# A change to a kernel

A Trainium2 kernel in raw Bass. Each change is traced through the code before it is run; then its result is given, and at the end why.

## The inputs

From the reference program:

~~~python
D_MODEL = 1024
BATCH = 1
SEQ = 1024
DEPTH = 1
DEC_BATCH = 8
DEC_SEQ = 8
PAST_LEN = 4096
PAGE_SIZE = 128
N_MEM = 256
D_CONV = 512
CONV_WIDTH = 31
N_HEADS = 8
HEAD_DIM = 64
D_ATT = N_HEADS * HEAD_DIM
N_IDX_HEADS = 8
IDX_DIM = 64
TOPK_MAX = 256
MEM_HEADS = 4
MEM_HEAD_DIM = 128
D_MEM = MEM_HEADS * MEM_HEAD_DIM
N_BRANCH = 3
D_FF = -(-8 * D_MODEL // (3 * 256)) * 256
Q_BLOCK = 128
EPS = 1e-6
NEG = -1e30
SPLITS = [2 * D_CONV, D_ATT, D_ATT, D_ATT, N_IDX_HEADS * IDX_DIM, IDX_DIM, N_IDX_HEADS, D_MEM, N_BRANCH * D_MODEL]
D_IN = sum(SPLITS)
kernel_name = 'hybrid_conv_dsa_mem_decoder_step'
_gather_rows = jax.vmap(lambda a, i: a[i])
_drawn_inputs = setup_inputs
def setup_inputs(seed: int = 0) -> dict:
    key = jax.random.key(seed)
    ks = jax.random.split(key, 32)
    f32 = jnp.float32
    n_pages = PAST_LEN // PAGE_SIZE
    n_used = DEC_BATCH * n_pages
    n_phys = n_used + max(1, n_used // 4)
    def nrm(k, shape, scale=1.0):
        return jax.random.normal(k, shape, f32) * scale
    def gain(k, shape):
        return 1.0 + 0.05 * jax.random.normal(k, shape, f32)
    page_table = jax.random.permutation(ks[0], n_phys)[:n_used].reshape(DEC_BATCH, n_pages).astype(jnp.int32)
    return {
        'x_prompt': nrm(ks[1], (BATCH, SEQ, D_MODEL)),
        'x_sample': nrm(ks[2], (DEC_BATCH, DEC_SEQ, D_MODEL)),
        'mem_prompt': nrm(ks[3], (BATCH, N_MEM, D_MODEL)),
        'cache_conv': nrm(ks[4], (DEPTH, DEC_BATCH, CONV_WIDTH - 1, D_CONV), 0.5),
        'cache_k': nrm(ks[5], (DEPTH, n_phys, PAGE_SIZE, N_HEADS, HEAD_DIM)),
        'cache_v': nrm(ks[6], (DEPTH, n_phys, PAGE_SIZE, N_HEADS, HEAD_DIM)),
        'cache_idx_k': nrm(ks[7], (DEPTH, n_phys, PAGE_SIZE, IDX_DIM)),
        'cache_mem_k': nrm(ks[8], (DEPTH, DEC_BATCH, N_MEM, MEM_HEADS, MEM_HEAD_DIM)),
        'cache_mem_v': nrm(ks[9], (DEPTH, DEC_BATCH, N_MEM, MEM_HEADS, MEM_HEAD_DIM)),
        'page_table': page_table,
        'g_mix': gain(ks[10], (DEPTH, D_MODEL)),
        'w_in': nrm(ks[11], (DEPTH, D_MODEL, D_IN), D_MODEL ** -0.5),
        'w_conv_dw': nrm(ks[12], (DEPTH, CONV_WIDTH, D_CONV), CONV_WIDTH ** -0.5),
        'b_conv_dw': nrm(ks[13], (DEPTH, D_CONV), 0.02),
        'g_conv_ln': gain(ks[14], (DEPTH, D_CONV)),
        'b_conv_ln': nrm(ks[15], (DEPTH, D_CONV), 0.02),
        'w_conv_out': nrm(ks[16], (DEPTH, D_CONV, D_MODEL), D_CONV ** -0.5),
        'w_att_out': nrm(ks[17], (DEPTH, D_ATT, D_MODEL), D_ATT ** -0.5),
        'g_mem': gain(ks[18], (DEPTH, D_MODEL)),
        'w_mem_kv': nrm(ks[19], (DEPTH, D_MODEL, 2 * D_MEM), D_MODEL ** -0.5),
        'w_mem_out': nrm(ks[20], (DEPTH, D_MEM, D_MODEL), D_MEM ** -0.5),
        'w_out': nrm(ks[21], (DEPTH, D_MODEL, D_MODEL), D_MODEL ** -0.5),
        'g_ffn': gain(ks[22], (DEPTH, D_MODEL)),
        'w_ffn_in': nrm(ks[23], (DEPTH, D_MODEL, 2 * D_FF), D_MODEL ** -0.5),
        'w_ffn_out': nrm(ks[24], (DEPTH, D_FF, D_MODEL), D_FF ** -0.5),
        'g_final': gain(ks[25], (D_MODEL,)),
    }
def setup_inputs(seed=0):
    import zlib
    import numpy as np
    out = dict(_drawn_inputs(seed))
    spreads = {}
    factors = {'b_conv_dw': 4.23, 'g_conv_ln': 2.88, 'b_conv_ln': 7.965}
    for name, (base, spread) in spreads.items():
        noise = np.random.default_rng([zlib.crc32(name.encode()), seed]).standard_normal(out[name].shape)
        drawn = base * np.exp(spread * noise) if base else spread * noise
        out[name] = __import__('jax').numpy.asarray(drawn.astype(out[name].dtype))
    for name, factor in factors.items():
        out[name] = (out[name] * factor).astype(out[name].dtype)
    return out
~~~

## The kernel

This version passes the check below. Parts that the changes do not touch are left out, as marked.

~~~python
from contextlib import ExitStack, contextmanager
import concourse.bass as bass
from concourse import mybir
F32 = mybir.dt.float32
F32R = mybir.dt.float32r
BF16 = mybir.dt.bfloat16
I32 = mybir.dt.int32
ALU = mybir.AluOpType
ACT = mybir.ActivationFunctionType
AX = mybir.AxisListType.X
P = 128
D = 1024
KD = D // P
NB3 = 3
SEQ = 1024
NSEQ, TDEC = 8, 8
NS = NSEQ * TDEC
NT = SEQ + NS
# ... lines 19 to 22 left out
DC, CW = 512, 31
KC = DC // P
HEADS, HD = 8, 64
DA = HEADS * HD
IDXD = 64
# ... lines 28 to 35 left out
EPS = 1e-6
# ... lines 37 to 39 left out
SPANS = [(0, 384), (384, 384), (768, 320)]
# ... lines 41 to 90 left out
class RmsNorm:
    def __init__(self, m, name, src, dst, gain, chunks, spans, sq, rstd, banks, src_ready=None):
        self.m, self.src, self.dst, self.gain, self.chunks, self.spans = m, src, dst, gain, chunks, spans
        self.sq, self.rstd, self.banks, self.src_ready = sq, rstd, banks, src_ready
        self.n = spans[-1][0] + spans[-1][1]
        self.squared = m.sem(name + "_squared")
        self.summed = m.sem(name + "_summed")
        self.inverted = m.sem(name + "_inverted")
        self.rooted = m.sem(name + "_rooted")
        self.chain = m.sem(name + "_chain")
        self.done = m.sem(name + "_done")
    def act(self, act):
        nc, n = self.m.nc, self.n
        for c in range(self.chunks):
            if c >= 2:
                act.wait_ge(self.summed, c - 1)
            nc.scalar.activation(self.sq[:, c % 2, 0:n], self.src[:, c, 0:n], ACT.Square).then_inc(self.squared, 1)
        act.wait_ge(self.inverted, 1)
        nc.scalar.activation(self.rstd[:, 0:n], self.rstd[:, 0:n], ACT.Sqrt).then_inc(self.rooted, 1)
    def pe(self, pe):
        nc = self.m.nc
        for c in range(self.chunks):
            pe.wait_ge(self.squared, c + 1)
            for s, (a, w) in enumerate(self.spans):
                mm = nc.tensor.matmul(self.banks[s][:, 0:w], self.m.ones[:, :], self.sq[:, c % 2, a:a + w],
                                      start=(c == 0), stop=(c == self.chunks - 1))
            mm.then_inc(self.summed, 1)
    def dve(self, dve):
        nc, n = self.m.nc, self.n
        dve.wait_ge(self.summed, self.chunks)
        for s, (a, w) in enumerate(self.spans):
            nc.vector.tensor_scalar(self.rstd[:, a:a + w], self.banks[s][:, 0:w], 1.0 / (self.chunks * P), EPS,
                                    ALU.mult, ALU.add).then_inc(self.chain, 1)
        dve.wait_ge(self.chain, len(self.spans))
        nc.vector.reciprocal(self.rstd[:, 0:n], self.rstd[:, 0:n]).then_inc(self.inverted, 1)
        dve.wait_ge(self.rooted, 1)
        for c in range(self.chunks):
            nc.vector.scalar_tensor_tensor(out=self.dst[:, c, 0:n], in0=self.src[:, c, 0:n],
                                           scalar=self.gain[:, c:c + 1], in1=self.rstd[:, 0:n],
                                           op0=ALU.mult, op1=ALU.mult).then_inc(self.done, 1)
        dve.wait_ge(self.done, self.chunks)
class Segment:
    def __init__(self, rounds, kc, slab, hi, lo, ready=(), token_major=False):
        self.rounds, self.kc, self.slab, self.hi, self.lo, self.ready = rounds, kc, slab, hi, lo, ready
        self.token_major = token_major
class SplitGemm:
    def __init__(self, m, ctx, name, segments, kc, side="left"):
        self.m, self.segments = m, segments
        def sb(n, dt):
            return ctx.enter_context(m.nc.sbuf_tensor(name + n, [P, 2, kc, P], dt, side=side))
# ... lines 141 to 144 left out
        self.emptied = [m.sem(f"{name}_emptied{s}") for s in range(2)]
# ... lines 146 to 152 left out
    def round_hi(self, act, g, r, r0, s):
        act.wait_ge(self.w_in[s], r * 16 + (r0 + 1) * 16)
        act.wait_ge(self.full[s], r * 3 + (3 * r0 + 3))
        self.m.nc.scalar.copy(self.w_hi[:, s, 0:g.kc, :], self.raw[:, s, 0:g.kc, :]).then_inc(self.hi_done, 1)
# ... lines 157 to 227 left out
def rounds(eng, start, end):
    if end - start == 1:
        yield start
    elif end > start:
        with eng.Fori(start, end) as i:
            yield i
# ... lines 234 to 312 left out
    def tensor_unit(self, pe, i, r, s):
        g, r0 = self.segments[i], self.first[i]
        pe.wait_ge(self.lo_done, r * 2 + (2 * r0 + s + 3))
        for n, (a, w) in enumerate(SPANS):
            pe.wait_ge(self.emptied[s], r * 3 + (3 * r0 + n + 1))
            self.product(g, s, n, a, w).then_inc(self.full[s], 1)
    def tensor_part(self, pe, i, r, s, n):
        g, r0 = self.segments[i], self.first[i]
        if n == 0:
            pe.wait_ge(self.lo_done, r * 2 + (2 * r0 + s + 3))
        pe.wait_ge(self.emptied[s], r * 3 + (3 * r0 + n + 1))
        self.product(g, s, n, *SPANS[n]).then_inc(self.full[s], 1)
# ... lines 325 to 338 left out
def stage_inputs(nc, m):
# ... lines 340 to 347 left out
    sums, rstd = m.room[:, small:small + nt], m.room[:, small + nt:small + 2 * nt]
# ... lines 349 to 351 left out
    with ExitStack() as ctx:
# ... lines 353 to 355 left out
        squared, s_mean, inverted, rooted = (m.sem("x_" + n) for n in ("squared", "mean", "inverted", "rooted"))
        weighted, normed, s_hi, s_lo = (m.sem("x_" + n) for n in ("weighted", "normed", "hi", "lo"))
        gemm = StepGemm(m, ctx, "idx", [Segment(2, KD, lambda r, s: wcols(m.w_in, r * (2 * P) + (O_QI + s * P), P),
                                                m.a_hi, m.a_lo),
                                        Segment(1, KD, lambda r, s: wcols(m.w_in, O_KI, P), m.a_hi, m.a_lo)], KD)
        s_rows, stored, s_twin = m.sem("idx_rows"), m.sem("idx_rows_stored"), m.sem("idx_keys_twice")
        with nc.Block() as block:
# ... lines 363 to 458 left out
            def _(act):
                def spill(n):
                    a, w = SPANS[n]
                    done = min(3 * (n + 1), nt)
# ... lines 463 to 546 left out
class Gather:
# ... lines 548 to 550 left out
    def __init__(self, nc, m, ctx):
        self.nc, self.m = nc, m
        def sb(name, shape, dt=F32):
            return ctx.enter_context(nc.sbuf_tensor(name, shape, dt, side="right"))
# ... lines 555 to 574 left out
        self.neg, self.weighed, self.inverted, self.normed = (m.sem("satt_" + n) for n in (
            "neg", "exp", "inverted", "normed"))
# ... lines 577 to 705 left out
    def dve_tick(self, dve, n):
# ... lines 707 to 722 left out
        if i >= 0 and at == 2 and i < NPAIR:
            dve.wait_ge(self.weighed, i + 1)
            nc.vector.reciprocal(self.total[:, :], self.total[:, :]).then_inc(self.inverted, 1)
            dve.wait_ge(self.inverted, i + 1)
# ... lines 727 to 765 left out
def gather_ticks():
    ticks, done = [], 0
# ... lines 768 to 773 left out
    for n in range(len(weight)):
        upto = start + (Gather.TICKS - start) * sum(weight[:n + 1]) // sum(weight)
        ticks.append(list(range(done, upto)))
        done = upto
    return ticks
def memory_attention(nc, m, mkvT, mkv, gather, ticks):
    NG = NSEQ // 4
    steps = QB + NSEQ + 2
    with ExitStack() as ctx:
# ... lines 783 to 789 left out
        total = ctx.enter_context(nc.sbuf_tensor("mem_total", [P, 2, 4], F32))
# ... lines 791 to 803 left out
        s_sneg, s_sexp, s_sinv, s_snorm = (m.sem("memc_" + n) for n in ("negmax", "exp", "inverted", "normed"))
# ... lines 805 to 920 left out
        def vector(dve):
            def invert(i):
                dve.wait_ge(s_exp, i + 1)
                nc.vector.reciprocal(total[:, i % 2, :], total[:, i % 2, :]).then_inc(s_inv, 1)
# ... lines 925 to 961 left out
            def sample_normalise(g):
                dve.wait_ge(s_sexp, g + 1)
                nc.vector.reciprocal(total[:, 0, g:g + 1], total[:, 0, g:g + 1]).then_inc(s_sinv, 1)
# ... lines 965 to 988 left out
        def scalar(act):
# ... lines 990 to 999 left out
            def normalise(i):
                act.wait_ge(s_inv, i + 1)
                for h in range(MH):
                    n = nc.scalar.activation(prob[:, i % 2, h, :], prob[:, i % 2, h, :], ACT.Copy,
                                             scale=total[:, i % 2, h:h + 1])
# ... lines 1005 to 1073 left out
def sample_taps(nc, m, dve, products, windowed, summed):
# ... lines 1075 to 1077 left out
    for t in range(TDEC):
        if t:
            dve.wait_ge(summed, t)
        nc.vector.tensor_tensor(window, m.us[:, :, :, t:t + CW], taps, ALU.mult).then_inc(windowed, 1)
        dve.wait_ge(windowed, t + 1)
        nc.vector.tensor_reduce(dst[:, :, :, t], window, AX, ALU.add).then_inc(summed, 1)
    dve.wait_ge(summed, TDEC)
    for c in range(KC):
        nc.vector.tensor_scalar(m.cT[:, c, SEQ:NT], m.cT[:, c, SEQ:NT], m.bdw_sb[:, c:c + 1], None, ALU.add
                                ).then_inc(summed, 1)
    dve.wait_ge(summed, TDEC + KC)
class NarrowGemm(StepGemm):
# ... lines 1090 to 1103 left out
    def banks_free(self, pe, u, n):
        other, rounds_done = 1 - u % 2, (u - 1) // 2 + 1
        pe.wait_ge(self.emptied[other], 3 * rounds_done + n + 1)
    def span(self, pe, u, n):
# ... lines 1108 to 1111 left out
        self.product(self.segments[i], s, n, *SPANS[n]).then_inc(self.full[s], 1)
# ... lines 1113 to 1123 left out
def first_products(nc, m, score, gemm):
# ... lines 1125 to 1129 left out
    GLU_UNITS, KEY_UNITS, V_UNIT, G_UNIT, NU = 2 * KC, DA // P, 2 * KC + DA // P, 2 * KC + 2 * DA // P, \
# ... lines 1131 to 1134 left out
    with ExitStack() as ctx:
        gate = ctx.enter_context(nc.sbuf_tensor("first_out", [P, 2, NT], F32))
# ... lines 1137 to 1147 left out
        gate_out = [m.sem(f"first_spilled{s}") for s in range(2)]
# ... lines 1149 to 1244 left out
        def tensor(pe):
# ... lines 1246 to 1274 left out
            def new_keys():
                pe.wait_ge(s_relu, NSTEP)
                pe.wait_ge(s_hev[1], NC2)
                for i in range(NPAIR):
                    mm = nc.tensor.matmul(m.B[4][:, i * NS:(i + 1) * NS], m.q_idx[:, i, :], m.kiT[:, SEQ:NT],
# ... lines 1280 to 1286 left out
            def row_turn(t):
                if t == 0:
                    pe.wait_ge(gemm.emptied[1], 3 + 3 * gemm.first[2])
                    pe.wait_ge(s_u, KC + 1)
                if t >= 2:
                    pe.wait_ge(s_re, t - 1)
                for c in range(4):
# ... lines 1294 to 1296 left out
                    elif t == QB + 1:
                        src, w = m.u[:, c, UL + SEQ - P:UL + SEQ], P
# ... lines 1299 to 1313 left out
            def value_rows(r):
                r0 = gemm.first[2] + r
                pe.wait_ge(gemm.lo_done, 2 * r0 + 4)
                for p in range(5):
                    if p < 3:
                        pe.wait_ge(gemm.emptied[1], 3 * r0 + 3)
# ... lines 1320 to 1329 left out
                for s in range(2):
                    nc.tensor.matmul(m.B[1][:, 256 + 2 * s:258 + 2 * s], m.ones[:, :], m.ones[:, 0:2], start=True, stop=True
# ... lines 1332 to 1340 left out
            def history(g):
                if g == 1:
                    pe.wait_ge(s_samp, 5)
                for c in range(KC):
# ... lines 1345 to 1347 left out
            def tap_weights():
                pe.wait_ge(h_in, 48)
                for c in range(KC):
# ... lines 1351 to 1354 left out
            for u in range(NU):
# ... lines 1356 to 1358 left out
                for n in range(3):
# ... lines 1360 to 1363 left out
                    elif n == 0 and u % 2 == 0:
# ... lines 1365 to 1373 left out
        def scalar(act):
            pages = [(PPC - 1, par) for par in range(2)]
            def place(u):
                if u < GLU_UNITS:
                    return lambda a, w: gate[:, u % 2, a:a + w]
                if u < V_UNIT:
                    return lambda a, w: m.kT[:, u - GLU_UNITS, a:a + w]
                return lambda a, w: gate[:, u % 2, a:a + w]
            def evac(u, n):
                i, r, s, r0 = gemm.unit(u)
                a, w = SPANS[n]
# ... lines 1385 to 1391 left out
                if n == 0 and u >= G_UNIT:
                    act.wait_ge(gate_out[s], 16 * (V_ROUNDS + (u - G_UNIT) // 2))
                gemm.wait_full(act, r, s, gemm.first[i], n)
                nc.scalar.activation(place(u)(a, w), m.B[n][:, 0:w], ACT.Sigmoid if sigmoid else ACT.Copy
                                     ).then_inc(gemm.emptied[s], 1)
                if n == 2 and u < GLU_UNITS and s == 1:
                    act.wait_ge(gemm.emptied[1], 3 * r0 + 6)
                    act.sem_inc(s_glu, 1)
                if n == 2 and u >= G_UNIT:
                    act.wait_ge(gemm.emptied[s], 3 * r0 + 6)
                    act.dma_start(m.gate_spill[:, u - G_UNIT:u - G_UNIT + 1, :], gate[:, s:s + 1, :]
                                  ).then_inc(gate_out[s], 16)
            def evac_values(r):
                if r == 0:
                    act.wait_ge(s_u, KC + 1)
                for s in range(2):
                    if r:
                        act.wait_ge(gate_out[s], 16 * r)
                    for n in range(2):
                        p = 2 * s + n
                        act.wait_ge(s_v, 5 * r + p + 1)
                        nc.scalar.copy(gate[:, s, n * 512:(n + 1) * 512], m.B[p % 3][:, :]).then_inc(s_ve, 1)
# ... lines 1414 to 1418 left out
                for s in range(2):
                    act.sem_inc(gemm.emptied[s], 3)
                    act.dma_start(m.o_vp.rearrange("(t p) n -> p t n", p=P)[:, 4 * s:4 * s + 4, r * 2 * P:(r + 1) * 2 * P],
                                  gate[:, s, 0:SEQ].rearrange("p (t n) -> p t n", n=2 * P)).then_inc(gate_out[s], 16)
# ... lines 1423 to 1426 left out
            def row_copy(t):
# ... lines 1428 to 1432 left out
                if t <= QB + 1:
                    act.wait_ge(s_re, t + 1)
                    if t <= QB:
                        a = TOKEN_TILES[t][0]
                        dst, src = m.o_kp[a:a + w, :] if a < SEQ else m.o_ks[:, :], row[0:w, :]
# ... lines 1438 to 1440 left out
            def step(n):
# ... lines 1442 to 1446 left out
                if 1 <= n <= NSTEP:
# ... lines 1448 to 1450 left out
                    nc.scalar.activation(relus[(n - 1) % NRELU], m.B[4][:, :], ACT.Relu, scale=IDXD ** -0.5
# ... lines 1452 to 1458 left out
                if n == LAST:
                    act.wait_ge(s_dots, NSTEP + 1)
                    act.wait_ge(s_ws, NSTEP)
                    nc.scalar.activation(relus[0][:, 0:NPAIR * NS], m.B[4][:, 0:NPAIR * NS], ACT.Relu,
                                         scale=IDXD ** -0.5).then_inc(s_relu, 1)
# ... lines 1464 to 1466 left out
            def tap_weights():
                act.wait_ge(s_t, 1)
                nc.scalar.copy(m.wdw[:, :, :], m.B[5][:, 0:KC * CW].rearrange("p (c k) -> p c k", c=KC)).then_inc(s_te, 1)
            def history(g):
                act.wait_ge(s_t, g + 2)
                for c in range(KC):
# ... lines 1473 to 1477 left out
            for u in range(NU):
# ... lines 1479 to 1481 left out
                for n in range(3):
# ... lines 1483 to 1486 left out
                    elif n == 0 and u % 2 == 0:
# ... lines 1488 to 1499 left out
            for s in range(2):
                act.wait_ge(gate_out[s], 16 * (V_ROUNDS + NG1 // 2))
            act.wait_ge(vs_out, 16)
        def vector(dve):
# ... lines 1504 to 1507 left out
            for par in range(2):
                for h in range(HEADS):
                    o = (h % 2) * 64
                    src = m.qi[o:o + 64, h // 2, SEQ:NT].rearrange("p (i a t) -> p i a t", a=2, t=TDEC)
# ... lines 1512 to 1569 left out
            dve.wait_ge(s_u, KC + 1)
            dve.wait_ge(s_zero, 1)
            conv_taps(nc, m, dve, early_tap, range(KC))
# ... lines 1573 to 1579 left out
def score_parts(nc, m, gemm):
# ... lines 1581 to 1586 left out
    with nc.sbuf_tensor("pidx_relu_out", [P, 2, SEQ], F32) as relu:
# ... lines 1588 to 1609 left out
        def scalar(act):
            for s in range(2):
                act.sem_inc(gemm.full[s], 3)
            for n, (b, h) in enumerate(steps):
# ... lines 1614 to 1619 left out
                nc.scalar.activation(relu[:, n % 2, 0:L], m.BB[:, 1024 * (n % 4):1024 * (n % 4) + L], ACT.Relu,
                                     scale=IDXD ** -0.5).then_inc(s_relu, 1)
# ... lines 1622 to 1670 left out
def second_products(nc, m, mkvT, mkv, gemm):
    with ExitStack() as ctx:
        gate = ctx.enter_context(nc.sbuf_tensor("second_out", [P, 2, NT], F32))
        gate_out = [m.sem(f"second_spilled{s}") for s in range(2)]
        hi, lo = m.a_hi, m.a_lo
        NG2 = (NB3 * KD - NG1) // 2
        F, seg = gemm.first[4:], gemm.segments[4:]
        R0, NU = F[0], 2 * F[-1]
        NR = F[-1] - R0
# ... lines 1680 to 1689 stand in the diff
        cnt, other, flip, noflip, offset, limit, need = (one(n, F32) for n in (
            "count", "other_half", "flip", "noflip", "offset", "limit", "need"))
        isneg, bound, cand, keep = (one(n, I32) for n in ("isneg", "bound", "cand", "keep"))
        order = m.room[:, R_B:R_B + SW]
        above = m.room[:, R_C:R_C + SW // 2].bitcast(BF16)
# ... lines 1695 to 1708 left out
        memx = mkv
        memT = memx.rearrange("p t (k n) -> p k t n", k=KD)
        mem_rstd = ctx.enter_context(nc.sbuf_tensor("mem_root", [P, 2], F32))[:, :]
        mem_in, mem_turned, mem_ev = m.sem("mem_in"), m.sem("mem_turned"), m.sem("mem_evac")
        mem_sq, mem_inv, mem_root, mem_chain, mem_done = (m.sem("memnorm_" + n) for n in (
            "squared", "inverted", "rooted", "chain", "done"))
        NSLAB = 5
        slabs = [ctx.enter_context(nc.sbuf_tensor("memkv_w", [P, KD, P], F32))[:, :, :], gemm.raw[:, 0], gemm.raw[:, 1],
                 gate[:, 0, 0:KD * P].rearrange("p (k n) -> p k n", k=KD),
                 gate[:, 1, 0:KD * P].rearrange("p (k n) -> p k n", k=KD)]
# ... lines 1719 to 1721 left out
        def sync(sp):
# ... lines 1723 to 1732 left out
            sp.dma_start(memx[:, :, :], m.mem_prompt.rearrange("(t p) n -> p t n", p=P)).then_inc(mem_in, 16)
            for u in range(2 * R0 + 2, NU):
                gemm.load_weights(sp, u)
            for c in range(KD):
                if c in (1, 2):
                    sp.wait_ge(gemm.lo_done, 2 * gemm.first[-1] + c)
                elif c in (3, 4):
                    sp.wait_ge(gate_out[c - 3], 16 * (NR + 1))
                elif c > 4:
# ... lines 1742 to 1752 left out
        def gpsimd(pool):
# ... lines 1754 to 1756 left out
            for u in range(2 * R0 + 2, NU):
                gemm.lower(pool, u)
        def tensor(pe):
            def memory_turned(n0):
                pe.wait_ge(mem_done, 2)
                for n in (n0, n0 + 1):
                    if n >= 2:
                        pe.wait_ge(mem_ev, n - 1)
                    for k in range(4):
                        at = (4 * (n % 2) + k) * P
                        mm = nc.tensor.transpose(m.B[6 + n % 2][:, k * P:(k + 1) * P], memx[:, n // 2, at:at + P],
                                                 m.ident[:, :])
                    mm.then_inc(mem_turned, 1)
            for n in range(3):
                gemm.banks_free(pe, 2 * R0, n)
                gemm.tensor_part(pe, 4, 0, 0, n)
            pe.wait_ge(m.new_score, 1)
            pe.wait_ge(m.score_halves[0], NC2)
            gemm.tensor_unit(pe, 4, 0, 1)
            with rounds(pe, 1, RN) as r:
                for s in range(2):
# ... lines 1778 to 1798 stand in the diff
            gemm.tensor_segment(pe, 6)
            pe.wait_ge(mem_ev, 4)
            for c in range(KD):
                pe.wait_ge(kv_w_in[c % NSLAB], 16 * (c // NSLAB + 1))
                if c >= 2:
                    pe.wait_ge(kv_ev, c - 1)
# ... lines 1805 to 1810 left out
            pe.wait_ge(gemm.emptied[0], 3 * gemm.first[-1] + 3)
# ... lines 1812 to 1828 left out
        def scalar(act):
            def evac_gates(r, s, r0):
                act.wait_ge(gate_out[s], r * 16 + (r0 - R0 + 1) * 16)
                gemm.evac(act, r, s, r0, lambda a, w: gate[:, s, a:a + w], ACT.Sigmoid)
                act.wait_ge(gemm.emptied[s], r * 3 + (3 * r0 + 6))
                act.dma_start(m.gate_spill[:, bass.ds(r * 2 + (NG1 + s), 1), :], gate[:, s:s + 1, :]
                              ).then_inc(gate_out[s], 16)
            def evac_queries(r, s, r0, scale):
                act.wait_ge(gate_out[s], r * 16 + (r0 - R0 + 1) * 16)
                gemm.evac(act, r, s, r0, lambda a, w: gate[:, s, a:a + w], scale=scale)
                act.wait_ge(gemm.emptied[s], r * 3 + (3 * r0 + 6))
                act.dma_start(m.queries_spill[:, bass.ds(r * 2 + (2 * (r0 - R0 - NG2) + s), 1), :], gate[:, s:s + 1, :]
                              ).then_inc(gate_out[s], 16)
            def evac_memory_queries(r, s, r0):
                evac_queries(r, s, r0, MD ** -0.5)
            def evac_own_queries(r, s, r0):
                evac_queries(r, s, r0, HD ** -0.5)
            for s in range(2):
                act.sem_inc(gate_out[s], 16)
            g = seg
            for r in range(RN):
# ... lines 1850 to 1881 stand in the diff
            for s in range(2):
                evac_gates(NG2 - 1, s, R0)
                gemm.round_hi(act, g[1], 0, F[1], s)
            for i, evac in ((1, evac_memory_queries), (2, evac_own_queries)):
                for n in (2 * i - 2, 2 * i - 1):
                    act.wait_ge(mem_turned, n + 1)
                    for k in range(4):
                        c = 4 * (n % 2) + k
                        cp = nc.scalar.activation(memx[:, n // 2, c * P:(c + 1) * P],
                                                  m.B[6 + n % 2][:, k * P:(k + 1) * P], ACT.Identity,
                                                  scale=m.g_mem_sb[:, c:c + 1])
                    cp.then_inc(mem_ev, 1)
                for r in range(2):
                    for s in range(2):
                        evac(r, s, F[i])
                        if r == 0:
                            gemm.round_hi(act, g[i], 1, F[i], s)
                        elif i == 1:
                            gemm.round_hi(act, g[2], 0, F[2], s)
# ... lines 1901 to 1907 left out
            for s in range(2):
                act.wait_ge(gate_out[s], 16 * (NR + 1))
                act.wait_ge(gemm.emptied[s], 3 * gemm.first[-1] + 3)
            act.wait_ge(c_out, 16)
        def vector(dve):
            link = Link(dve, s_set)
            score = m.sscore
            dve.wait_ge(m.rows_turned, QB + 3)
            sample_taps(nc, m, dve, m.smask[:, 0:2 * KC * NSEQ * CW].bitcast(F32), s_window, s_sample)
            dve.wait_ge(s_pages, 16 * 16)
            dve.wait_ge(s_within, 1)
            link(nc.vector.tensor_scalar(pagesf[:, :], page_of[:, :], float(PAGE), 1.0, ALU.mult, ALU.add))
# ... lines 1920 to 1936 stand in the diff
                nc.vector.tensor_copy(other[0:64, :], src[64:128, :])
                return nc.vector.tensor_copy(other[64:128, :], src[0:64, :])
            def add_halves():
                return nc.vector.tensor_tensor(cnt[:, :], cnt[:, :], other[:, :], ALU.add)
            link(count(0.0, ALU.is_ge))
            link(swap_halves(cnt))
            link(add_halves())
            link(nc.vector.tensor_scalar(isneg[:, :], cnt[:, :], float(TOPK), None, ALU.is_lt))
            link(nc.vector.tensor_scalar(flip[:, :], cnt[:, :], float(TOPK), 2.0, ALU.is_ge, ALU.mult))
            link(nc.vector.tensor_scalar(flip[:, :], flip[:, :], -1.0, None, ALU.add))
# ... lines 1947 to 1969 stand in the diff
                                        ALU.mult, ALU.add)
                link(nc.vector.tensor_scalar(limit[64:128, :], cnt[0:64, :], noflip[0:64, 0:1], offset[0:64, 0:1],
                                             ALU.mult, ALU.add))
                link(nc.vector.scalar_tensor_tensor(out=keep[:, :], in0=cnt[:, :], scalar=flip[:, 0:1],
                                                    in1=limit[:, :], op0=ALU.mult, op1=ALU.is_gt))
# ... lines 1975 to 2020 left out
def prompt_attention(nc, m, gather, ticks, memory_out):
# ... lines 2022 to 2032 left out
    with ExitStack() as ctx:
        prob = ctx.enter_context(nc.sbuf_tensor("att_prob", [P, 2, 2, SEQ], F32))
        pT = ctx.enter_context(nc.sbuf_tensor("att_probT", [P, 2, 2, QB, P], F32))
        negtop = ctx.enter_context(nc.sbuf_tensor("att_negtop", [P, 2, 2], F32))
        total = ctx.enter_context(nc.sbuf_tensor("att_total", [P, 2, HEADS], F32))
# ... lines 2038 to 2125 left out
        def vector(dve):
# ... lines 2127 to 2145 left out
            def invert(b):
                dve.wait_ge(s_exp, 2 * NJ2 * (b + 1))
                nc.vector.reciprocal(total[:, b % 2, :], total[:, b % 2, :]).then_inc(s_rec, 1)
# ... lines 2149 to 2240 left out
def merge_parts(nc, m, gemm, order, gate):
# ... lines 2242 to 2247 left out
    def gate_used(eng, u):
        b, j = units[u]
        if b == 0:
            eng.wait_ge(gemm.emptied[u % 2], 3 * (u // 2) + 6)
# ... lines 2252 to 2256 left out
    def sync(sp):
# ... lines 2258 to 2262 left out
        def gates(u):
# ... lines 2264 to 2266 left out
            sp.dma_start(gate[:, u % 2, :], m.gate_spill[:, order[b][2] * KD + j, :]).then_inc(g_in[u % 2], 16)
# ... lines 2268 to 2283 left out
    def vector(dve):
# ... lines 2285 to 2291 left out
        for u, (b, j) in enumerate(units):
# ... lines 2293 to 2300 left out
            for n, (a, w) in enumerate(SPANS):
                gemm.wait_full(dve, r, s, first[b], n)
                g = gate[:, u % 2, a:a + w]
                nc.vector.tensor_tensor(g if b else m.merged[j][:, a:a + w], m.B[3 * s + n][:, 0:w], g, ALU.mult
                                        ).then_inc(gemm.emptied[s], 1)
            if b:
                dve.wait_ge(gemm.emptied[s], 3 * (u // 2) + 6)
                if b == 2:
                    dve.wait_ge(s_sum, j + 1)
                nc.vector.tensor_tensor(m.merged[j], m.merged[j], gate[:, u % 2, :], ALU.add).then_inc(s_sum, 1)
        rest(dve, nc.vector.tensor_tensor, KD - 1)
    def scalar(act):
# ... lines 2313 to 2316 left out
        def weight_half(u):
            i = u // KD
            gemm.round_hi(act, gemm.segments[i], u % KD // 2, gemm.first[i], u % 2)
# ... lines 2320 to 2342 left out
def last_rows_late(pe, gemm, g, s, full, wait_last, late=1):
    nc = gemm.m.nc
    for part in (range(g.kc - late), range(g.kc - late, g.kc)):
        if part[0] == g.kc - late:
            wait_last()
        for n, (a, w) in enumerate(SPANS):
# ... lines 2349 to 2356 left out
class PlacedGemm(StepGemm):
    def __init__(self, m, name, raw, w_hi, w_lo):
# ... lines 2359 to 2363 left out
        self.emptied = [m.sem(f"{name}_emptied{s}") for s in range(2)]
class FfnPlan:
# ... lines 2366 to 2371 left out
    SPARE = GATE + 2 * ROW
    R_AT, R_BT, R_TAIL = R_A * 4, R_B * 4, (R_C + 4 * NT) * 4
# ... lines 2374 to 2381 left out
class FastWeights:
    N = 7
    SUMS = {1: 0, 2: 2, 4: 1, 6: 3}
    def __init__(self, m, name, raw, sums, hi, lo):
        self.m, self.raw, self.sums, self.hi, self.lo = m, raw, sums, hi, lo
        self.w_in = [m.sem(f"{name}_w_in{s}") for s in range(2)]
        self.summed, self.hi_done, self.lo_done, self.used = (
            m.sem(f"{name}_w_{n}") for n in ("summed", "hi_done", "lo_done", "used"))
# ... lines 2390 to 2397 left out
    def add_up(self, dve, j):
# ... lines 2399 to 2404 left out
        nc.vector.tensor_tensor(s1, a21, a22, ALU.add).then_inc(self.summed, 1)
        nc.vector.tensor_tensor(s3, a11, a21, ALU.subtract).then_inc(self.summed, 1)
        dve.wait_ge(self.summed, 4 * j + 1)
        nc.vector.tensor_tensor(s2, s1, a11, ALU.subtract).then_inc(self.summed, 1)
        dve.wait_ge(self.summed, 4 * j + 3)
        nc.vector.tensor_tensor(s4, a12, s2, ALU.subtract).then_inc(self.summed, 1)
    def upper(self, act, j, i):
        self.arrived(act, j)
        if i in self.SUMS:
            act.wait_ge(self.summed, 4 * j + self.SUMS[i] + 1)
# ... lines 2415 to 2421 left out
def ffn_parts(nc, m, gemm, plan, merged_lo):
# ... lines 2423 to 2431 left out
    rstd = plan.in_room("ffn_mean_square", plan.R_AT + R1, [P, NT])
    sq = plan.tensor("ffn_square", plan.SPARE, [P, NT])
# ... lines 2434 to 2483 left out
    s_bhi, s_blo, s_blast, s_t = (m.sem("ffn_in_" + n) for n in ("upper", "lower", "lower_last", "sums"))
    s_sum, s_ms, s_inv, s_root = (m.sem("ffnnorm_" + n) for n in ("summed", "means", "inverted", "rooted"))
# ... lines 2486 to 2568 left out
    def gpsimd(pool):
        def square_sum(u):
            if u:
# ... lines 2572 to 2574 left out
                nc.gpsimd.tensor_tensor(rstd[:, :], rstd[:, :], sq[:, :], ALU.add).then_inc(s_acc, 1)
        def scale(j):
            pool.wait_ge(s_silu, j + 1)
            nc.gpsimd.tensor_tensor(a_out[:, :], a_out[:, :], rstd[:, :], ALU.mult).then_inc(s_scaled, 1)
# ... lines 2579 to 2604 left out
    def tensor(pe):
# ... lines 2606 to 2628 left out
        pe.wait_ge(gemm.emptied[0], 3 * first[SEG] + 3)
        last_rows_late(pe, gemm, gemm.segments[SEG], 0, gemm.full[0], all_merged, late=2)
# ... lines 2631 to 2634 left out
        for j in range(KF):
            for i in range(7):
# ... lines 2637 to 2643 left out
                if i == 0:
                    if j:
                        pe.wait_ge(s_a1, j)
                    else:
                        pe.wait_ge(gemm.emptied[0], 3 * first[SEG + 1] + 3)
                elif i == 1:
                    if j:
                        pe.wait_ge(s_c12, j)
                    else:
                        pe.wait_ge(gemm.emptied[1], 3 * first[SEG + 1] + 3)
# ... lines 2654 to 2673 left out
        for v, (p, u) in enumerate(UNITS):
# ... lines 2675 to 2683 left out
            if u == 0:
                pe.wait_ge(gemm.emptied[s], 3 * R + 3)
# ... lines 2686 to 2688 left out
            for k, (n, a, w) in todo:
# ... lines 2690 to 2692 left out
                if u and k == 0:
                    pe.wait_ge(gemm.emptied[s], 3 * R + n + 1)
# ... lines 2695 to 2700 left out
    def scalar(act):
# ... lines 2702 to 2715 left out
        for u in range(KD):
# ... lines 2717 to 2719 left out
            act.wait_ge(gemm.emptied[u % 2], 3 * (first[SEG] + q + 1) + 3)
# ... lines 2721 to 2725 left out
            nc.scalar.activation(sq[:, :] if u else rstd[:, :], xt[:, :], ACT.Square).then_inc(s_sq, 1)
# ... lines 2727 to 2749 left out
        for j in range(KF):
# ... lines 2751 to 2759 left out
            for i in range(7):
                if j + 1 < KF:
                    weights.upper(act, j + 1, i)
                if j == 0 and i in (0, 6):
# ... lines 2764 to 2766 left out
                    nc.scalar.activation(half, half, ACT.Sqrt).then_inc(s_root, 1)
# ... lines 2768 to 2779 left out
    def vector(dve):
# ... lines 2781 to 2789 left out
        def invert(n):
            half = rstd[:, n * NH:(n + 1) * NH]
            dve.wait_ge(s_ms, n + 1)
            nc.vector.reciprocal(half, half).then_inc(s_inv, 1)
# ... lines 2794 to 2797 left out
        for u in range(KD):
# ... lines 2799 to 2804 left out
            for n, (a, w) in enumerate(SPANS):
                gemm.wait_full(dve, q, s, first[SEG], n)
                nc.vector.tensor_tensor(xt[:, a:a + w], m.B[3 * s + n][:, 0:w], e_raw[:, q, s, a:a + w], ALU.add
                                        ).then_inc(gemm.emptied[s], 1)
# ... lines 2809 to 2829 left out
        for j in range(KF):
# ... lines 2831 to 2857 left out
            nc.vector.tensor_tensor(two(a_out[:, HALF1]), X, two(rstd[:, HALF1]), ALU.mult).then_inc(s_a1, 1)
# ... lines 2859 to 2872 left out
            nc.vector.tensor_tensor(a_out[:, HALF2], a_out[:, HALF2], rstd[:, HALF2], ALU.mult).then_inc(s_a2, 1)
# ... lines 2874 to 2880 left out
        for v, (p, u) in enumerate(UNITS):
# ... lines 2882 to 2884 left out
            for n, (a, w) in enumerate(SPANS):
                gemm.wait_full(dve, u // 2, s, first[SEG + 1 + p], n)
                x = m.x2[u][:, a:a + w]
                nc.vector.tensor_tensor(x, m.B[3 * s + n][:, 0:w], x, ALU.add).then_inc(gemm.emptied[s], 1)
            for c in chunks_at(v):
                f_lower(c)
        for s in range(2):
            dve.wait_ge(gemm.emptied[s], 3 * first[-1] + 3)
# ... lines 2893 to 2915 left out
def stage_output(nc, m):
    tiles = [(t * P, P) for t in range(QB)] + [(SEQ, NS)]
    nt = len(tiles)
    with ExitStack() as ctx:
        def sb(name, shape):
            return ctx.enter_context(nc.sbuf_tensor(name, shape, F32))
        y, gain = sb("y_rows", [P, 3, D]), sb("final_gain", [P, D])
        squares, sums, roots = sb("y_squares", [P, D]), sb("y_sums", [P, nt]), sb("y_roots", [P, nt])
        gain_in, turned, squared, s_mean, inverted, rooted = (m.sem("y_" + n) for n in (
# ... lines 2925 to 2929 left out
        with nc.Block() as block:
# ... lines 2931 to 2940 left out
            def _(act):
                def root(t):
                    w = tiles[t][1]
                    act.wait_ge(inverted, t + 1)
                    nc.scalar.activation(roots[0:w, t:t + 1], roots[0:w, t:t + 1], ACT.Sqrt).then_inc(rooted, 1)
# ... lines 2946 to 2955 left out
            def _(dve):
                def invert(t):
# ... lines 2958 to 2960 left out
                    nc.vector.tensor_scalar(r, sums[0:w, t:t + 1], 1.0 / D, EPS, ALU.mult, ALU.add).then_inc(s_mean, 1)
                    dve.wait_ge(s_mean, t + 1)
                    nc.vector.reciprocal(r, r).then_inc(inverted, 1)
                def scale(t):
                    w = tiles[t][1]
                    dve.wait_ge(rooted, t + 1)
                    if t >= 3:
                        dve.wait_ge(stored[t % 3], 16 * (t // 3))
                    nc.vector.scalar_tensor_tensor(out=y[0:w, t % 3, :], in0=rows(t), scalar=roots[0:w, t:t + 1],
                                                   in1=gain[0:w, :], op0=ALU.mult, op1=ALU.mult).then_inc(scaled, 1)
# ... lines 2971 to 2985 left out
def build(nc, io):
    with ExitStack() as ctx:
# ... lines 2988 to 2998 left out
        def sb(name, shape, dt=F32, c=ctx, side="left"):
            return c.enter_context(nc.sbuf_tensor(name, shape, dt, side=side))
        m.BB = ctx.enter_context(nc.psum_tensor("banks", [P, 8 * 512], F32))
        m.B = [m.BB[:, b * 512:(b + 1) * 512] for b in range(8)]
        m.ident, m.ones, m.tri = sb("ident", [P, P]), sb("ones", [P, P]), sb("tri", [P, P])
# ... lines 3004 to 3008 left out
        m.bdw_sb, m.gln_sb, m.bln_sb = (m.params[:, 4 * KD + i * KC:4 * KD + (i + 1) * KC] for i in range(3))
# ... lines 3010 to 3039 left out
        gemm = input_gemm(m, c_a)
# ... lines 3041 to 3060 left out
        gemm = PlacedGemm(m, "ffn", plan.tensor("ffn_w_raw", plan.G, [P, 2, KD, P]),
                          plan.tensor("ffn_w_hi", plan.G + plan.W, [P, 2, KD, P], F32R),
                          plan.tensor("ffn_w_lo", plan.G + 2 * plan.W, [P, 2, KD, P], F32R))
# ... lines 3064 to 3120 left out
~~~

## The check

Each version is built for the chip and then run in the instruction-level simulator with its race detector on. The run must end, and the outputs must be finite and agree with the reference within bounds. A version can fail by a data race, a semaphore race, a deadlock, NaN or inf, wrong values, a read of memory that it has not written, or a refusal by the build. The simulator fills memory that was never written with NaN and refuses most reads of bytes that still belong to an earlier tile.

## Change 1, to the kernel above

~~~diff
--- before.py
+++ after.py
@@ -1680,10 +1680,14 @@
         acc = m.cT
         sq = m.room[:, R_C:R_C + 2 * NT].rearrange("p (s n) -> p s n", s=2)
         s_mean, s_cent = m.sem("conv_mean"), m.sem("conv_centered")
-        norm = RmsNorm(m, "convnorm", acc, acc, m.gln_sb, KC, SPANS, sq, gate[:, 1, :], m.B[3:6])
+        rstd = sq[:, 0, :]
+        sum_spans = [(0, 512), (512, 512), (1024, NT - 1024)]
+        sums = [m.B[6][:, :], m.B[7][:, :], m.B[5][:, 512 - (NT - 1024):512]]
+        norm = RmsNorm(m, "convnorm", acc, acc, m.gln_sb, KC, sum_spans, sq, rstd, sums)
         s_silu, c_out = m.sem("conv_silu"), m.sem("conv_spilled")
         s_window, s_sample = m.sem("conv_sample_windows"), m.sem("conv_sample_taps")
-        RN = 3
+        RN = 4
+        BEFORE_MEAN, BEFORE_VARIANCE, BEFORE_SCALE = 3, 9, 11
         q_back = m.sem("queries_back")
         def one(name, dt):
             return ctx.enter_context(nc.sbuf_tensor("samp_" + name, [P, 1], dt))
@@ -1778,21 +1782,18 @@
                     gemm.tensor_unit(pe, 4, r, s)
             pe.wait_ge(m.rows_copied, QB + 3)
             pe.wait_ge(s_sample, TDEC + KC)
-            pe.wait_ge(gemm.emptied[1], 3 * (R0 + RN) + 3)
             for c in range(KC):
-                for n, (a, w) in enumerate(SPANS):
-                    mm = nc.tensor.matmul(m.B[3 + n][:, 0:w], m.ones[:, :], acc[:, c, a:a + w],
+                for n, (a, w) in enumerate(sum_spans):
+                    mm = nc.tensor.matmul(sums[n][:, 0:w], m.ones[:, :], acc[:, c, a:a + w],
                                           start=(c == 0), stop=(c == KC - 1))
             mm.then_inc(s_mean, 1)
-            for n in range(2):
-                gemm.tensor_part(pe, 4, RN, 0, n)
+            for s in range(2):
+                gemm.tensor_unit(pe, 4, RN, s)
             norm.pe(pe)
-            gemm.tensor_part(pe, 4, RN, 0, 2)
-            pe.wait_ge(norm.chain, 3)
-            gemm.tensor_unit(pe, 4, RN, 1)
             with rounds(pe, RN + 1, NG2) as r:
                 for s in range(2):
                     gemm.tensor_unit(pe, 4, r, s)
+            pe.wait_ge(norm.chain, 3)
             memory_turned(0)
             gemm.tensor_segment(pe, 5)
             memory_turned(2)
@@ -1850,32 +1851,37 @@
                 for s in range(2):
                     evac_gates(r, s, R0)
                     gemm.round_hi(act, g[0], r + 1, R0, s)
-                if r == RN - 1:
+                if r >= 2:
                     continue
                 act.wait_ge(mem_in, 16)
                 if r:
                     act.wait_ge(mem_sq, 1)
                 nc.scalar.activation(mkvT[:, 0:4, :].rearrange("p a n -> p (a n)"), memx[:, r, :], ACT.Square,
                                      accum_out=mem_rstd[:, r:r + 1]).then_inc(mem_sq, 1)
+            evac_gates(RN, 0, R0)
+            gemm.round_hi(act, g[0], RN + 1, R0, 0)
             act.wait_ge(s_cent, 3 * KC)
             for c in range(KC):
                 if c >= 2:
                     act.wait_ge(norm.summed, c - 1)
                 nc.scalar.activation(sq[:, c % 2, :], acc[:, c, :], ACT.Square).then_inc(norm.squared, 1)
-            act.wait_ge(mem_inv, 1)
-            nc.scalar.activation(mem_rstd, mem_rstd, ACT.Sqrt).then_inc(mem_root, 1)
-            evac_gates(RN, 0, R0)
-            gemm.round_hi(act, g[0], RN + 1, R0, 0)
+                if c == 1:
+                    act.wait_ge(mem_inv, 1)
+                    nc.scalar.activation(mem_rstd, mem_rstd, ACT.Sqrt).then_inc(mem_root, 1)
+                    evac_gates(RN, 1, R0)
+                    gemm.round_hi(act, g[0], RN + 1, R0, 1)
+            evac_gates(RN + 1, 0, R0)
+            gemm.round_hi(act, g[0], RN + 2, R0, 0)
             act.wait_ge(norm.inverted, 1)
-            nc.scalar.activation(gate[:, 1, :], gate[:, 1, :], ACT.Sqrt).then_inc(norm.rooted, 1)
+            nc.scalar.activation(rstd, rstd, ACT.Sqrt).then_inc(norm.rooted, 1)
+            evac_gates(RN + 1, 1, R0)
+            gemm.round_hi(act, g[0], RN + 2, R0, 1)
             for c in range(KC):
                 act.wait_ge(norm.done, c + 1)
                 nc.scalar.activation(acc[:, c, :], acc[:, c, :], ACT.Silu, bias=m.bln_sb[:, c:c + 1]).then_inc(s_silu, 1)
-            evac_gates(RN, 1, R0)
-            gemm.round_hi(act, g[0], RN + 1, R0, 1)
             act.wait_ge(s_silu, KC)
             act.dma_start(m.branch_spill[:, :, :], acc).then_inc(c_out, 16)
-            with rounds(act, RN + 1, NG2 - 1) as r:
+            with rounds(act, RN + 2, NG2 - 1) as r:
                 for s in range(2):
                     evac_gates(r, s, R0)
                     gemm.round_hi(act, g[0], r + 1, R0, s)
@@ -1920,17 +1926,35 @@
             link(nc.vector.tensor_tensor(rowcode.rearrange("p (g n) -> p g n", n=PAGE),
                                          pagesf[:, :].unsqueeze(2).to_broadcast([P, NPAGE // 2, PAGE]),
                                          within[:, :].unsqueeze(1).to_broadcast([P, NPAGE // 2, PAGE]), ALU.add))
-            dve.wait_ge(s_mean, 1)
-            for n, (a, w) in enumerate(SPANS):
+            def center():
+                dve.wait_ge(s_mean, 1)
+                for n, (a, w) in enumerate(sum_spans):
+                    for c in range(KC):
+                        nc.vector.scalar_tensor_tensor(out=acc[:, c, a:a + w], in0=sums[n][:, 0:w], scalar=-1.0 / DC,
+                                                       in1=acc[:, c, a:a + w], op0=ALU.mult, op1=ALU.add
+                                                       ).then_inc(s_cent, 1)
+                dve.wait_ge(s_cent, 3 * KC)
+                dve.wait_ge(mem_sq, 2)
+                nc.vector.tensor_scalar(mem_rstd, mem_rstd, 1.0 / D, EPS, ALU.mult, ALU.add).then_inc(mem_chain, 1)
+                dve.wait_ge(mem_chain, 1)
+                nc.vector.reciprocal(mem_rstd, mem_rstd).then_inc(mem_inv, 1)
+            def invert_variance():
+                dve.wait_ge(mem_root, 1)
+                for t in range(2):
+                    nc.vector.tensor_scalar(memx[:, t, :], memx[:, t, :], mem_rstd[:, t:t + 1], None, ALU.mult
+                                            ).then_inc(mem_done, 1)
+                dve.wait_ge(norm.summed, KC)
+                for n, (a, w) in enumerate(sum_spans):
+                    nc.vector.tensor_scalar(rstd[:, a:a + w], sums[n][:, 0:w], 1.0 / DC, EPS, ALU.mult, ALU.add
+                                            ).then_inc(norm.chain, 1)
+                dve.wait_ge(norm.chain, 3)
+                nc.vector.reciprocal(rstd, rstd).then_inc(norm.inverted, 1)
+            def scale():
+                dve.wait_ge(norm.rooted, 1)
                 for c in range(KC):
-                    nc.vector.scalar_tensor_tensor(out=acc[:, c, a:a + w], in0=m.B[3 + n][:, 0:w], scalar=-1.0 / DC,
-                                                   in1=acc[:, c, a:a + w], op0=ALU.mult, op1=ALU.add
-                                                   ).then_inc(s_cent, 1)
-            dve.wait_ge(s_cent, 3 * KC)
-            dve.wait_ge(mem_sq, 2)
-            nc.vector.tensor_scalar(mem_rstd, mem_rstd, 1.0 / D, EPS, ALU.mult, ALU.add).then_inc(mem_chain, 1)
-            dve.wait_ge(mem_chain, 1)
-            nc.vector.reciprocal(mem_rstd, mem_rstd).then_inc(mem_inv, 1)
+                    nc.vector.scalar_tensor_tensor(out=acc[:, c, :], in0=acc[:, c, :], scalar=m.gln_sb[:, c:c + 1],
+                                                   in1=rstd, op0=ALU.mult, op1=ALU.mult).then_inc(norm.done, 1)
+                dve.wait_ge(norm.done, KC)
             def count(threshold, op):
                 return nc.vector.tensor_scalar(m.smask[:, :], score, threshold, 0.0, op, ALU.add, accum_out=cnt[:, :])
             def swap_halves(src):
@@ -1947,23 +1971,13 @@
             nc.vector.tensor_scalar(noflip[:, :], flip[:, :], -1.0, None, ALU.mult)
             nc.vector.tensor_scalar(offset[:, :], flip[:, :], TOPK - 0.5, None, ALU.mult)
             link(nc.vector.tensor_scalar(bound[:, :], isneg[:, :], 31, None, ALU.logical_shift_left))
-            dve.wait_ge(mem_root, 1)
-            for t in range(2):
-                nc.vector.tensor_scalar(memx[:, t, :], memx[:, t, :], mem_rstd[:, t:t + 1], None, ALU.mult
-                                        ).then_inc(mem_done, 1)
-            dve.wait_ge(norm.summed, KC)
-            dve.wait_ge(gate_out[1], 16 * (RN + 1))
-            for n, (a, w) in enumerate(SPANS):
-                nc.vector.tensor_scalar(gate[:, 1, a:a + w], m.B[3 + n][:, 0:w], 1.0 / DC, EPS, ALU.mult, ALU.add
-                                        ).then_inc(norm.chain, 1)
-            dve.wait_ge(norm.chain, 3)
-            nc.vector.reciprocal(gate[:, 1, :], gate[:, 1, :]).then_inc(norm.inverted, 1)
-            dve.wait_ge(norm.rooted, 1)
-            for c in range(KC):
-                nc.vector.scalar_tensor_tensor(out=acc[:, c, :], in0=acc[:, c, :], scalar=m.gln_sb[:, c:c + 1],
-                                               in1=gate[:, 1, :], op0=ALU.mult, op1=ALU.mult).then_inc(norm.done, 1)
-            dve.wait_ge(norm.done, KC)
             for i in range(BITS):
+                if i == BEFORE_MEAN:
+                    center()
+                elif i == BEFORE_VARIANCE:
+                    invert_variance()
+                elif i == BEFORE_SCALE:
+                    scale()
                 link(nc.vector.tensor_scalar(cand[:, :], bound[:, :], 1 << (BITS - 1 - i), None, ALU.bitwise_or))
                 link(count(cand[:, :].bitcast(F32), ALU.is_ge))
                 nc.vector.tensor_scalar(limit[0:64, :], cnt[64:128, :], noflip[64:128, 0:1], offset[64:128, 0:1],
~~~

### Trace

1. Hunks in order.
 - Setup: `rstd = sq[:, 0, :]` replaces `gate[:, 1, :]`. `sum_spans` is (0,512), (512,512), (1024,64). `sums` is B[6], B[7] and B[5][:, 448:512]. `RN` goes 3 to 4, with bit positions 3, 9, 11.
 - PE: the wait on `gemm.emptied[1]` goes; both units of round 4 come before `norm.pe`; `wait_ge(norm.chain, 3)` moves to before `memory_turned(0)`.
 - ACT: squares, roots and Silu interleave with rounds 4 and 5; the loop starts at `RN + 2` = 6.
 - DVE: `center`, `invert_variance` and `scale` move into the bit loop; the wait on `gate_out[1]` goes.

2. Shapes. NT = 1088, so the spans sum to 512 + 512 + 64. Each fp32 output fits one bank. `RmsNorm.n` is 1024 + 64 = 1088, and its `pe` indexes `banks[s]` for three spans. Three increments on `norm.chain` and 3*KC = 12 on `s_cent` match the waits. DVE reads one PSUM input per instruction and writes SBUF. These operands are legal.

3. Does `rstd` in sq slot 0 overwrite live squares? ACT writes slot 0 at c = 0 and c = 2. PE reads it for c = 2 and then signals `summed` = 3. DVE writes `rstd` after `dve.wait_ge(norm.summed, KC)`, value 4, so the PE reads and the ACT writes that fed them are finished. `Sqrt` waits for `norm.inverted`, and `scale` waits for `norm.rooted`. The order is complete.

4. Do the squares overwrite each other? c = 2 waits `summed` 1 and c = 3 waits `summed` 2, which closes both slots. The region R_C is shared with `above`. The first printed bit-loop lines use smask, cand, cnt, limit and keep. The users of `above` are in omitted lines, as is the place of `rowcode`; `rowcode` was already written before the squares in the old order.

5. Removed wait on `gate_out[1]`. It protected DVE's write to `gate[:, 1, :]` from the spill DMA. The new norm never touches gate. The next evacuation into gate slot 1 waits in `evac_gates`: `gate_out[s]` at 16*(r + 1). Nothing is lost.

6. B[6] and B[7]. The mean is written by PE after `rows_copied` QB+3 and `new_score`. Variance reuses these banks: `norm.pe` waits `squared` 1, and the first square waits `s_cent` 12, so DVE's mean reads are over. `memory_turned` then writes B[6], B[7] after `norm.chain` 3, so the variance reads are over. Earlier omitted users cannot be traced.

7. B[5] bytes. Span 2 of slot 1 writes `m.B[3 * s + n][:, 0:w]` width 320, columns 0..319. The sums use 448..511. No bytes overlap, which is why the `emptied[1]` wait has no byte to protect.

8. B[5] written bits. A `start` matmul clears the bits of the whole bank, by the Trainium skill's PSUM page. Is any group open across another's start? The mean's 12 matmuls run consecutively on PE. Units (4,0), (4,1) follow whole. `norm.pe` is again consecutive, after unit (4,1) has ended. Only finished groups lose bits; data stay. Values survive.

9. B[5] as a bank. After mean, PE goes to unit (4,1), writing B[5][0:320] once `emptied[1]` allows, while DVE may still read B[5][448:512] in `center`. Likewise the mean matmuls may write B[5] while ACT evacuates unit (3,1), and c = 1 of `norm.pe` may write while ACT evacuates (4,1). No printed wait orders these pairs. The Trainium skill's PSUM page says that such accesses in one bank and quadrant collide even at disjoint columns, and asks for guarding by bank. On the chip this is a real hazard.

10. Does the check order by bytes or by banks? In `value_rows`, chunk p = 4 lands in B[4 % 3] = B[1]. Then PE writes `m.B[1][:, 256 + 2 * s:258 + 2 * s]`, in columns that avoid a 256-wide result. If ACT had already drained B[1], those columns would not need avoiding. The placement suggests that same-bank, disjoint-column access is accepted in a version that passes. Omitted lines may hold a wait there, so this is evidence and no proof; the bank question stays open.

11. Cycle of waits? ACT rounds 0..3 evacuate and prepare round 4. PE reaches mean after `s_sample`, which DVE gives before the bits. ACT takes (4,0), fed by PE after mean, then waits `s_cent` 12. DVE's `center` at bit 3 needs `s_mean` and `mem_sq` 2, given at r = 0, 1 since `if r >= 2: continue`. ACT squares c = 0, 1, waits `mem_inv`, given by `center`, and evacuates (4,1), which PE issued before `norm.pe`. PE sums c = 0, 1 meanwhile; ACT then squares 2, 3. No cycle.

12. Second half. PE needs upper parts of (5,0) and (5,1): prepared after evacuating (4,0) and (4,1). ACT evacuates (5,0), prepares (6,0), and waits `inverted`. DVE at bit 9 waits `mem_root` and `summed` 4, both already issued by ACT and PE. At bit 11 it waits `rooted`, which comes before ACT's (5,1). ACT's Silu waits `norm.done` c+1, and PE can wait meanwhile. The last trip is (NG2-2), then `evac_gates(NG2 - 1, s, R0)`. Rounds 0-3, 4, 5, 6..NG2-2, NG2-1 are each done once if NG2 is at least 7; NG1 is in an omitted line.

13. DVE order. `memx` is scaled after `mem_root` 1, and `memory_turned` waits `mem_done` 2. The reciprocals wait `mem_chain` 1 and `norm.chain` 3. `scale` ends with `wait_ge(norm.done, KC)`, and Silu reads chunk c only after that increment. `acc` in `center` is written after `s_mean`, so PE's reads are finished. The `s_cent` wait covers the squares.

14. Weighing. Byte order, counts, values and progress close on printed lines. The riskiest new access is B[5][:, 448:512] beside the product in columns 0..319: the bytes are kept apart by `[:, 0:w]` with w = 320, but no wait separates the bank. If the check judges banks, a conflict comes first; the column placement in `value_rows` points to bytes. The forecast is a narrow pass, with the bank conflict as the main alternative.

Verdict before the run: it passes the check (chance of passing: 60 in 100).

### Result

The version failed with a data race.

~~~text
PsumBankConflict: PSUM bank conflict (core 0): Activation READ(banks) and the earlier PE WRITE(banks) both use PSUM bank 5, partitions 0-31, and nothing orders them: the earlier instruction is PE instruction #3391 and engine Activation is only synchronized with PE instructions through #3382.
Prior Instruction I-7146 :  PE Matmult out=[dt.float32@banks_set+3008:[[4096, 128], [1, 64]]] in=[dt.float32@room_set+7552:[[16248, 128], [1, 64]], dt.float32@ones_set:[[128, 128], [1, 128]]] start_tensor_calc=False stop_tensor_calc=False tile_size=(128, 128) tile_position=(0, 0) 
Current Instruction I-9681 : ACT Activation wait:S[in_full1]>=51 out=[dt.float32@second_out_set+1856:[[2176, 128], [1, 320]]] in=[dt.float32@banks_set+2560:[[4096, 128], [1, 320]], 0, 1, 0] func=ActivationFunctionType.Sigmoid  update:S[in_emptied1]++1
~~~

## Trying a fix

Step 9 found it. `banks_set+3008` is column 448 of B[5]; the PE write without start or stop is the mean matmul at c = 2. `banks_set+2560` is ACT's evacuation of (3,1), span 2. Order is needed there, around `norm.pe`, and before (4,1) and (5,1) write B[5].

~~~diff
--- before.py
+++ after.py
@@ -1783,4 +1783,5 @@
             pe.wait_ge(m.rows_copied, QB + 3)
             pe.wait_ge(s_sample, TDEC + KC)
+            pe.wait_ge(gemm.emptied[1], 3 * (R0 + RN) + 3)
             for c in range(KC):
                 for n, (a, w) in enumerate(sum_spans):
@@ -1788,11 +1789,19 @@
                                           start=(c == 0), stop=(c == KC - 1))
             mm.then_inc(s_mean, 1)
-            for s in range(2):
-                gemm.tensor_unit(pe, 4, RN, s)
+            gemm.tensor_unit(pe, 4, RN, 0)
+            for n in range(3):
+                if n == 2:
+                    pe.wait_ge(s_cent, 3 * KC)
+                gemm.tensor_part(pe, 4, RN, 1, n)
+            pe.wait_ge(gemm.emptied[1], 3 * (R0 + RN + 1) + 3)
             norm.pe(pe)
-            with rounds(pe, RN + 1, NG2) as r:
+            gemm.tensor_unit(pe, 4, RN + 1, 0)
+            for n in range(3):
+                if n == 2:
+                    pe.wait_ge(norm.chain, 3)
+                gemm.tensor_part(pe, 4, RN + 1, 1, n)
+            with rounds(pe, RN + 2, NG2) as r:
                 for s in range(2):
                     gemm.tensor_unit(pe, 4, r, s)
-            pe.wait_ge(norm.chain, 3)
             memory_turned(0)
             gemm.tensor_segment(pe, 5)
~~~

Every change of user of B[5] now has a wait: `emptied[1]` before each group of sums, `s_cent` 12 and `norm.chain` 3 before the next product there. ACT squares c = 0 and 1 and empties (4,1) without needing `summed`, and DVE reaches both readings without round 5, so no cycle appears. The remaining risk is a second fault in left-out lines, such as a use of R_C or of banks 6 and 7. Chance of passing: 84 in 100.

The patched version passed the check.

The pass confirms that the added waits remove the reported conflict and that no deadlock follows; the patched version was not run on a chip. The patch cures the fault. All its waits were tested together, so none is proven alone. It gives up overlap: the `emptied[1]` wait before `norm.pe` also holds back the sums in B[6] and B[7], which do not share the product's bank, and span 2 of (4,1) waits for `center`.

## Why change 1 failed

The rule that decides is per bank and quadrant, from the Trainium skill's PSUM page; disjoint columns are no exemption. Before the change, `emptied[1]` guarded the mean, and `wait_ge(norm.chain, 3)` before `tensor_unit(pe, 4, RN, 1)` kept that product behind DVE's reads. A chip could be harmed whenever the two accesses overlap in time: the page measures TensorE write against ScalarE read as `PSUM_COLLISION`, with wrong read data.

The trace in hindsight. Step 9 reached the cause, with the unit and bank right, and called it a real hazard. Step 10 then discounted it, while calling the question open: "same-bank, disjoint-column access is accepted in a version that passes". That was inferred from the columns of tiny B[1] matmuls in `value_rows`, without showing that any other engine's access was unordered with them. The message shows that the check's detector judges PSUM by bank. Step 14 rests its forecast on the same inference where it says that the placement in `value_rows` "points to bytes".

Step 7 is true of bytes where it says the removed `emptied[1]` wait "has no byte to protect", but bytes are the wrong measure: the wait had bank 5 to protect. Step 9 names only c = 1 of `norm.pe`, but c = 0 is equally unordered. It also misses a pair: with `wait_ge(norm.chain, 3)` moved behind the rounds, span 2 of unit (5,1) may write B[5] while DVE reads the variance sums there in `invert_variance`. The patched version orders this by waiting for `norm.chain` at 3 before that span.

Step 9's other two pairs, c = 1 of `norm.pe` against the evacuation of (4,1) and `center` against unit (4,1), were not reported, and no run tested them alone. The patched version orders both.

To carry over. When sums are placed in spare columns of a PSUM bank that a running product also uses, look for an order, by a direct wait or a chain of waits, between the accesses of any two of PE, ACT and DVE to that bank and quadrant, whichever comes first. Disjoint columns do not replace that order.
